# A change to a kernel

A Trainium2 kernel in raw Bass. Each change is traced through the code before it is run; then its result is given, and at the end why.

## The inputs

From the reference program:

~~~python
D_MODEL = 2048
BATCH = 1
SEQ = 256
DEPTH = 1
CHUNK = 64
D_MIX = D_MODEL
N_GROUPS = 4
GROUP_W = D_MIX // N_GROUPS
HEAD_DIM = 64
A_HEADS = GROUP_W // HEAD_DIM
A_HEAD_DIM = HEAD_DIM
A_LORA_W = 64
A_LORA_A = 64
A_LORA_G = 128
A_GN_EPS = A_HEAD_DIM * 1e-5
B_HEADS = GROUP_W // HEAD_DIM
B_HEAD_DIM = HEAD_DIM
IDX_HEADS = 4
IDX_DIM = 64
TOPK_MAX = 256
Q_BLOCK = 128
C_HEADS = GROUP_W // HEAD_DIM
C_HEAD_DIM = HEAD_DIM
LEFT_CHUNKS = 8
REL_CLIP = 256
D_HEADS = GROUP_W // HEAD_DIM
D_KEY_DIM = HEAD_DIM // 2
D_VAL_DIM = HEAD_DIM
RET_GN_EPS = 1e-5
D_FF = 256 * ((8 * D_MODEL // 3 + 255) // 256)
CONV_W = 3
LN_EPS = 1e-5
DEEPNORM_ALPHA = (2 * DEPTH) ** 0.25
DEEPNORM_BETA = (8 * DEPTH) ** -0.25
A_SPLITS = (GROUP_W, GROUP_W, GROUP_W, A_LORA_W, A_LORA_A, A_LORA_G)
B_SPLITS = (GROUP_W, B_HEAD_DIM, B_HEAD_DIM, IDX_HEADS * IDX_DIM, IDX_DIM, IDX_HEADS)
C_SPLITS = (GROUP_W, GROUP_W, GROUP_W)
A_COLS = sum(A_SPLITS)
B_COLS = sum(B_SPLITS)
def setup_inputs(seed: int = 0) -> dict:
    key = jax.random.key(seed)
    ks = iter(jax.random.split(key, 32))
    nrm = lambda shape, scale: jax.random.normal(next(ks), shape, F32) * scale
    L = DEPTH
    return {
        'x': nrm((BATCH, SEQ, D_MODEL), 1.0),
        'c': nrm((BATCH, D_MODEL), 1.0),
        'w_mod': nrm((L, D_MODEL, 6 * D_MODEL), 0.2 * D_MODEL ** -0.5),
        'b_mod': nrm((L, 6 * D_MODEL), 0.01),
        'w_in': nrm((L, D_MODEL, N_IN), D_MODEL ** -0.5),
        'rwkv_mu': jax.random.uniform(next(ks), (L, A_COLS), F32),
        'rwkv_w0': jax.random.uniform(next(ks), (L, GROUP_W), F32, -6.0, 1.0),
        'rwkv_w2': nrm((L, A_LORA_W, GROUP_W), 0.1 * A_LORA_W ** -0.5),
        'rwkv_a0': nrm((L, GROUP_W), 0.1),
        'rwkv_a2': nrm((L, A_LORA_A, GROUP_W), 0.1 * A_LORA_A ** -0.5),
        'rwkv_g2': nrm((L, A_LORA_G, GROUP_W), A_LORA_G ** -0.5),
        'rwkv_kk': 0.85 + nrm((L, GROUP_W), 0.05),
        'rwkv_ka': 1.0 + nrm((L, GROUP_W), 0.05),
        'rwkv_rk': nrm((L, A_HEADS, A_HEAD_DIM), 0.1),
        'rwkv_ln_g': 1.0 + nrm((L, GROUP_W), 0.02),
        'rwkv_ln_b': nrm((L, GROUP_W), 0.02),
        'chunk_rel_bias': nrm((L, C_HEADS, 2 * REL_CLIP + 1), 0.1),
        'w_out': nrm((L, D_MIX, D_MODEL), DEEPNORM_BETA * D_MIX ** -0.5),
        'ln1_g': 1.0 + nrm((L, D_MODEL), 0.02),
        'ln1_b': nrm((L, D_MODEL), 0.02),
        'w_up': nrm((L, D_MODEL, 2 * D_FF), D_MODEL ** -0.5),
        'conv_w': nrm((L, CONV_W, D_FF), CONV_W ** -0.5),
        'conv_b': nrm((L, D_FF), 0.02),
        'w_down': nrm((L, D_FF, D_MODEL), DEEPNORM_BETA * D_FF ** -0.5),
        'ln2_g': 1.0 + nrm((L, D_MODEL), 0.02),
        'ln2_b': nrm((L, D_MODEL), 0.02),
    }
def setup_inputs(seed=0):
    import zlib
    import numpy as np
    out = dict(_drawn_inputs(seed))
    spreads = {}
    factors = {'b_mod': 3.5,
     'rwkv_w2': 8.0,
     'rwkv_a0': 8.0,
     'rwkv_a2': 8.0,
     'rwkv_kk': 8.0,
     'rwkv_ka': 7.767,
     'rwkv_ln_g': 25.128,
     'rwkv_ln_b': 26.469,
     'chunk_rel_bias': 41.836,
     'ln1_g': 2.714,
     'ln1_b': 2.771,
     'conv_b': 8.0,
     'ln2_g': 22.997,
     'ln2_b': 22.07}
    for name, (base, spread) in spreads.items():
        noise = np.random.default_rng([zlib.crc32(name.encode()), seed]).standard_normal(out[name].shape)
        drawn = base * np.exp(spread * noise) if base else spread * noise
        out[name] = jnp.asarray(drawn.astype(out[name].dtype))
    for name, factor in factors.items():
        out[name] = (out[name] * factor).astype(out[name].dtype)
    return out
~~~

## The kernel

This version passes the check below. Parts that the changes do not touch are left out, as marked.

~~~python
import concourse.bass as bass
from concourse import mybir
from contextlib import ExitStack
D, T, P = 2048, 256, 128
KT = D // P
CHUNK, HD = 64, 64
GW = 512
HEADS = GW // HD
D_FF = 256 * ((8 * D // 3 + 255) // 256)
FT = D_FF // P
A_COLS, B_COLS, C_COLS, D_COLS = 3 * GW + 256, GW + 2 * HD + 4 * 64 + 64 + 4, 3 * GW, 2 * 256 + 2 * GW
B0, C0, D0 = A_COLS, A_COLS + B_COLS, A_COLS + B_COLS + C_COLS
# ... lines 13 to 17 left out
TOPK = T // 4
RING = 4
AHEAD = 3
FIRST_RING = 8
N_IN_BLOCKS, N_OUT_BLOCKS, N_UP, N_DOWN_BLOCKS = 12, 4, D_FF // 512, 4
CH_IN = KT // 2
CH_DOWN = FT // 2
ROW1_LAST = RING + 2
N0_OUT = N_IN_BLOCKS * CH_IN - CH_IN // 2
N0_UP = N0_OUT + N_OUT_BLOCKS * CH_IN
N0_DOWN = N0_UP + 2 * N_UP * CH_IN
N_ALL = N0_DOWN + N_DOWN_BLOCKS * CH_DOWN
MOD_W = 1024
MOD_PARTS = 6 * D // MOD_W
MODS_IN = (MOD_PARTS - 2) * KT
MOD_LAPS = 4 * KT // FIRST_RING + (MODS_IN - 4 * KT) // RING
# ... lines 34 to 44 left out
RW = ["turn", "gram"] + [f"{s}{l}" for l in range(1, LEVELS + 1) for s in ("ld", "dx")] + \
# ... lines 46 to 48 left out
UNITS = HEADS // 2
# ... lines 50 to 56 left out
def chunk_at(n):
    g, i = divmod(n, GROUP_CHUNKS)
    if g < GROUPS:
        b = [K_BLOCK, K_BLOCK, LORA, R_BLOCK, R_BLOCK, V_BLOCK, V_BLOCK][i]
        return (b, 4 * g, 4) if b == LORA else (b, 4 * g + 2 * (i in (1, 4, 6)), 2)
    if n < 4 * CH_IN:
        return QI_BLOCK, 4 * (n - GROUPS * GROUP_CHUNKS), 4
    if n < 5 * CH_IN + 4:
        return (4, 2 * (n - 4 * CH_IN), 2) if n < 5 * CH_IN else (5, 4 * (n - 5 * CH_IN), 4)
    b, j = divmod(n + 4, CH_IN)
    return b, 2 * j, 2
DONE_IN = {23: K_BLOCK, 24: LORA, 26: R_BLOCK, 28: V_BLOCK, 32: QI_BLOCK} | \
          {40: 4, 44: 5, 52: 6, 60: 7, 74: 8, 76: 9, 84: 10, 92: 11}
DONE_AT = {b: n for n, b in DONE_IN.items()}
MIXED = {K_BLOCK: 0, LORA: 4, R_BLOCK: 6, V_BLOCK: 10}
EARLY = [10, 14]
ROW1_OUT = RING
SETUP = {(23, 1): "squares", (24, 1): "norms", (26, 0): "lora gates", (25, 0): "inverse", (25, 1): "widen", (26, 1): "spread",
         (29, 1): "lora", (30, 1): "cumulate", (31, 1): "hats", (32, 0): "masks"}
# ... lines 76 to 83 stand in the diff
    return (k // len(RW), RW[k % len(RW)]) if 0 <= k < UNITS * len(RW) else (None, "")
def finish_step(n, half):
    u, stage = rw_stage(n, half)
    if u and stage in FINISH:
        return u - 1, FINISH.index(stage)
    k = 2 * (n - RW_TO) + half
    return (UNITS - 1, k) if 0 <= k < 4 else (None, None)
def mix_step(n, half):
    a = 2 * (n - AT_FROM) + half
    return MIX[a] if 0 <= a < len(MIX) else (None, 0)
def mods_at(n, half):
    if n < RW_FROM:
        return int(n >= FIRST_CHUNKS and half == 1)
# ... lines 97 to 109 stand in the diff
        stage = (k - 2 * RW_FROM) % len(RW)
        free = k < 2 * (RW_FROM - 5) or (3 <= stage <= 12 if k < 2 * RW_TO else k < 2 * AT_FROM + 4)
        if part <= 6 and q >= (part + 1) * KT and free:
            turns[divmod(k, 2)] = part
            part += 1
        q += mods_at(*divmod(k, 2))
    assert part == 7 and q == MODS_IN - KT, (part, q)
    return turns
def step(names, name, u):
    return u * len(names) + names.index(name) + 1
def encoder_layer(nc, x, c, w_mod, b_mod, w_in, rwkv_mu, rwkv_w0, rwkv_w2, rwkv_a0, rwkv_a2, rwkv_g2,
                  rwkv_kk, rwkv_ka, rwkv_rk, rwkv_ln_g, rwkv_ln_b, chunk_rel_bias, w_out, ln1_g, ln1_b,
                  w_up, conv_w, conv_b, w_down, ln2_g, ln2_b, const_f, const_b, out):
    f32, f32r, bf16 = mybir.dt.float32, mybir.dt.float32r, mybir.dt.bfloat16
    ALU, ACT, AX = mybir.AluOpType, mybir.ActivationFunctionType, mybir.AxisListType
# ... lines 125 to 138 left out
    ACC, LATE = sb("ACC", [P, 2, MOD_W], 96), sb("LATE", [P, MOD_W], 139)
# ... lines 140 to 164 left out
    PB, PTB = sb("PB", [P, 2, 384], 147), sb("PTB", [P, 2, 384], 150)
    SC, RL, SEL = sb("SC", [P, 384], 153), sb("RL", [P, 2, T], 154.5), sb("SEL", [P, 384], 156.5, bf16)
    STD, BIA = sb("STD", [P, 2, 384], 157.25), sb("BIA", [P, HEADS, T], 160.25)
# ... lines 168 to 193 left out
    IDENT, ONES, HEADS2, FLIP = cf("ident"), cf("ones"), cf("heads2"), cf("flip")
# ... lines 195 to 205 left out
    with ExitStack() as ctx:
# ... lines 207 to 209 left out
        MM = ctx.enter_context(nc.psum_tensor("M", [P, 4, 512], f32))
        G, M = [GG[:, i, :] for i in range(4)], [MM[:, i, :] for i in range(4)]
        raw_in = [sem(f"raw_in{i}") for i in range(RING)]
        mod_in = [sem(f"mod_in{i}") for i in range(FIRST_RING)]
        hi_done, lo_done = sem("hi_done"), sem("lo_done")
        w_used = sem("w_used")
        evac = [sem("evac_even"), sem("evac_odd")]
        mod_done, mod_sum, mod_col = sem("mod_done"), sem("mod_sum"), sem("mod_col")
# ... lines 218 to 232 left out
        at_s, at_max, at_exp, at_turn, at_pt, at_pv, at_y = (sem("at_" + n) for n in
                                                            ("s", "max", "exp", "turn", "pt", "pv", "y"))
        ret_s, ret_m, ret_pv, ret_y, d_done = (sem("ret_" + n) for n in ("s", "m", "pv", "y", "done"))
        y_pe, y_hi, y_lo = sem("y_pe"), sem("y_hi"), sem("y_lo")
        gb_dve, gb_pe, gb_act = sem("gb_dve"), sem("gb_pe"), sem("gb_act")
# ... lines 238 to 252 left out
        def raw_count(n):
            double = sum(1 for m in range(n % RING, min(n + 1, N0_OUT), RING) if chunk_at(m)[0] == 5)
            return 16 * (n // RING + 1 + double)
        RAW_SHIFT = raw_count(N0_OUT) - 16 * (N0_OUT // RING + 1)
# ... lines 257 to 294 left out
        def _(sp):
# ... lines 296 to 317 left out
            def load_bias():
                sp.wait_ge(a_done, 1)
                sp.dma_start(BIA[:, :, :], bass.AP(tensor=chunk_rel_bias.tensor, offset=129,
                                                   ap=[[1, P], [513, HEADS], [1, T]])).then_inc(bias_in, 16)
            for n in range(N0_OUT):
                b, kt, kts = chunk_at(n)
                if n == 0:
                    sp.wait_ge(mod_done, 10)
                if n >= RING:
                    sp.wait_ge(w_used if n - RING < WHOLE else lo_done, n - RING + 1)
                if n == FIRST_CHUNKS:
                    sp.wait_ge(mod_done, 4 * KT - 4)
# ... lines 330 to 347 left out
                if n == AT_FROM + AHEAD:
                    load_bias()
            with sp.Fori(0, N_OUT_BLOCKS) as b:
                for j in range(CH_IN):
                    sp.wait_ge(lo_done, b * CH_IN + (N0_OUT + j - RING + 1))
                    sp.dma_start(RAW[:, j % RING, :, :], wo[:, 2 * j:2 * j + 2, ds(b * 512, 512)])\
                      .then_inc(raw_in[j % RING], 16)
            with sp.Fori(0, N_UP) as i:
                for j in range(2 * CH_IN):
                    half, jj = divmod(j, CH_IN)
# ... lines 358 to 378 left out
        def _(pool):
# ... lines 380 to 383 left out
            for q in range(4 * KT):
                m, t = divmod(q, KT)
                if q >= FIRST_RING:
                    pool.wait_ge(mod_done, q - FIRST_RING + 1)
# ... lines 388 to 390 left out
            def parts(first, last, turn):
                with pool.Fori(first, last) as m:
                    for t in range(KT):
                        pool.wait_ge(mod_done, m * KT + (turn * KT + t - RING + 1))
# ... lines 395 to 398 left out
            def last_of_in(ts):
                for t in ts:
                    pool.wait_ge(mod_done, 9 * KT + t - RING + 1)
                    pool.dma_start(MODR[:, t % RING, :], wm[:, t, 9 * MOD_W:10 * MOD_W]).then_inc(mod_in[t % RING], 16)
            b_row = lambda at: b_mod[0:1, at * P:at * P + D].rearrange("a (s n) -> a s n", s=2)
            pool.wait_ge(at_y, 2)
# ... lines 405 to 410 left out
            def last_parts(i, ks):
                for k in ks:
                    pool.wait_ge(mod_done, i * 8 + (MODS_IN + k - RING + 1))
# ... lines 414 to 431 left out
            pool.wait_ge(gb_act, 8)
# ... lines 433 to 437 left out
        def _(act):
            def split_hi(n):
                if n < WHOLE or n >= N_ALL:
                    return
                s = n % RING
                act.wait_ge(raw_in[s], raw_count(n))
                if RING <= n < N_ALL - ROW1_LAST + RING:
                    act.wait_ge(w_used, n - RING + 1)
                if n < N0_OUT and chunk_at(n)[0] == 5:
                    act.activation(narrow(WHI, s), narrow(RAW, s), ACT.Copy).then_inc(hi_done, 1)
                else:
                    act.activation(split_weights(n)[0], RAW[:, s, :, :], ACT.Copy).then_inc(hi_done, 1)
# ... lines 450 to 462 left out
            for n in range(AHEAD):
                split_hi(n)
            for kt in range(KT):
                if kt and kt % 4 == 0:
                    for n in range((kt // 4 - 1) * GROUP_CHUNKS, kt // 4 * GROUP_CHUNKS):
                        split_hi(n + AHEAD)
                act.wait_ge(h_new, kt + 1)
                act.activation(HHI[:, kt, :], XT[:, kt, :], ACT.Copy).then_inc(h_hi, 1)
            def evac_in(b):
# ... lines 472 to 486 left out
                elif b == 5:
                    act.activation(DUP[0:64, :, :], IDENT[0:64, 0:64].unsqueeze(1).broadcast_to((64, 2, 64)), ACT.Copy)
# ... lines 489 to 544 left out
            def rwkv(u, stage):
                def pe():
                    act.wait_ge(rw_pe, step(RW, stage, u))
                if stage == "turn":
                    pe()
                    odd = IDENT[:, 1:P:2].rearrange("p (b t) -> p t b", t=2).unsqueeze(2).broadcast_to((P, 2, 4, 32))
# ... lines 551 to 586 left out
                    act.activation(SA[:, :], M[0][:, 0:128], ACT.Copy).then_inc(rw_act, 1)
                elif stage == "y1":
                    pe()
                    act.activation(YA[:, 1, u * P:u * P + 64], M[2][:, 0:64], ACT.Copy)
                    act.activation(YA[:, 1, u * P + 64:(u + 1) * P], M[3][:, 0:64], ACT.Copy).then_inc(rw_act, 1)
            def head_norm(part, y, squares, s, count):
                if part == 0:
                    act.wait_ge(centred, count)
                    act.activation(squares, y, ACT.Square).then_inc(squared, 1)
                else:
                    act.wait_ge(var_sum, count)
                    act.activation(RS[:, s], S2[:, s], ACT.Sqrt).then_inc(std_done, 1)
            def indexer(i):
                act.wait_ge(ix_pe, i + 1)
                if i >= 2:
# ... lines 602 to 610 stand in the diff
                    for t, (a, b) in enumerate([(0, 128), (128, 384)]):
                        k = g * 16 + t * 8 + h
# ... lines 613 to 624 stand in the diff
                    for t in range(2):
                        act.activation(YD[:, t, :], M[2 + t][:, :], ACT.Copy).then_inc(ret_y, 1)
            def norm_d(part, late=False):
                if part == 0 or late:
                    head_norm(part, YD[:, :, :], YSQ[:, :, :], slice(0, 16), UNITS + 1)
            def y_bank(k):
                return G[k % 2] if k < BESIDE else M[k % 2]
            def y_tiles(k):
                act.wait_ge(y_pe, k + 1)
                r = ORDER[k]
                act.activation(HHI[:, 2 * r:2 * r + 2, :], y_bank(k)[:, :], ACT.Copy).then_inc(y_hi, 1)
            due = None, None
            for n in range(FIRST_CHUNKS, N0_OUT):
                for half in range(2):
                    u, f = due
                    if f in (0, 1):
                        head_norm(f, YA[:, :, u * P:(u + 1) * P], YSU[:, :, :], slice(4 * u, 4 * u + 4), u + 1)
                    if half == 1:
                        split_hi(n + AHEAD)
                    u, stage = rw_stage(n, half)
                    kind, a = mix_step(n, half)
                    if (n, half) in SETUP:
                        setup(SETUP[n, half])
                    elif stage:
                        rwkv(u, stage)
                    elif kind == "indexer":
# ... lines 651 to 657 stand in the diff
                        split_hi(N0_OUT + AHEAD)
                        norm_d(a)
                    if (n, half) in TURNED:
                        y_tiles(ORDER.index(TURNED[n, half]))
                    due = finish_step(n, half)
                if n == DONE_AT[5]:
                    act.wait_ge(vw_pe, 1)
                    act.activation(BK[:, :, :], G[3][:, :], ACT.Copy).then_inc(evac[1], 1)
                    turned = G[2][:, :].rearrange("p (w t n) -> p w t n", w=2, t=2)
                    act.activation(BVW[:, :, 0:64], turned[:, 0, :, 64:128], ACT.Copy)
                    act.activation(BVW[:, :, 64:68], turned[:, 1, :, 64:68], ACT.Copy).then_inc(evac[1], 1)
                if n == DONE_AT[10] - 1:
                    act.wait_ge(a_done, 1)
                if n + 1 < N0_OUT and n + 1 in DONE_IN:
                    evac_in(DONE_IN[n + 1])
            norm_d(1, late=True)
            split_hi(N0_OUT + 1 + AHEAD)
            evac_in(N_IN_BLOCKS - 1)
            for n in range(N0_OUT + 2, N0_OUT + 6):
                split_hi(n + AHEAD)
            y_tiles(6)
            y_tiles(7)
            for i, nb in enumerate((2, 3, 0, 1)):
                act.wait_ge(gb_pe, i + 1)
                act.activation(GB1[:, nb * 512:(nb + 1) * 512], M[nb][:, :], ACT.Identity, bias=ONES[:, 0:1]).then_inc(gb_act, 1)
            for n in range(N0_OUT + 6, N0_UP - AHEAD):
                split_hi(n + AHEAD)
            for t in range(2):
                act.wait_ge(ln_var, t + 1)
                act.activation(MV[:, 4 * t + 2:4 * t + 3], MV[:, 4 * t + 1:4 * t + 2], ACT.Sqrt,
                               bias=EPS[:, 0:1]).then_inc(ln_std, 1)
                if t == 0:
                    for n in range(N0_UP, N0_UP + AHEAD):
                        split_hi(n)
# ... lines 692 to 696 left out
            for r in range(1, 8, 2):
# ... lines 698 to 713 left out
                if kt in EARLY:
                    split_hi(N0_UP + AHEAD + EARLY.index(kt))
# ... lines 716 to 718 left out
            def up_block(i, early=0):
                for j in range(2 * CH_IN):
                    if j >= early:
                        split_hi_at((j + AHEAD) % RING, i * (2 * CH_IN // RING) + (N0_UP + j + AHEAD) // RING,
                                    i * (2 * CH_IN) + (N0_UP + j + AHEAD))
# ... lines 724 to 748 left out
            for n in range(N0_DOWN, N_ALL):
                split_hi(n + AHEAD)
# ... lines 751 to 753 left out
                if n == N0_DOWN + 2:
                    act.wait_ge(w_used, N0_DOWN)
                    for nb in range(4):
                        act.activation(GB2[:, nb * 512:(nb + 1) * 512], G[nb][:, :], ACT.Identity, bias=ONES[:, 0:1]).then_inc(gb_act, 1)
# ... lines 758 to 762 left out
        def _(dve):
# ... lines 764 to 769 left out
            def split_lo(n):
# ... lines 771 to 774 left out
                if n < N0_OUT and chunk_at(n)[0] == 5:
# ... lines 776 to 784 left out
            def mod_add(m, t):
                q = m * KT + t
                s, w, landed = mod_slot(q)
                dve.wait_ge(mod_in[s], landed)
                a, ck = ACC[:, m % 2, :] if m < 9 else LATE[:, :], CC[:, t:t + 1]
                if t == 0:
                    if 2 <= m < 9:
                        dve.wait_ge(mod_sum, m - 1)
                    ins = dve.tensor_scalar(a, w, ck, None, ALU.mult)
                else:
                    dve.wait_ge(mod_done, q)
                    ins = dve.scalar_tensor_tensor(a, w, ck, a, ALU.mult, ALU.add)
                ins.then_inc(mod_done, 1)
            def mod_cols(m):
                dve.wait_ge(mod_sum, m + 1)
                if m < GROUPS:
                    two = lambda a: a[:, 0:32].rearrange("p (s k) -> p s k", s=2)[:, :, 4 * m:4 * m + 4]
                    dve.tensor_tensor(two(MC), M[3][:, 0:8].rearrange("p (s k) -> p s k", s=2), two(BMC), ALU.add)\
                       .then_inc(mod_col, 1)
                    return
                at = slice(8 * m + 16, 8 * m + 24)
                dve.tensor_tensor(MC[:, at], M[3][:, 0:8], BMC[:, at], ALU.add)\
                   .then_inc(mod_col, 1)
# ... lines 808 to 812 left out
            for t in range(KT):
                mod_add(0, t)
# ... lines 815 to 827 left out
            for g in range(GROUPS):
                mod_add(g + 1, 0)
                mod_cols(g)
# ... lines 831 to 833 left out
                mod_add(g + 1, 1)
                for kt in range(4 * g, 4 * g + 4):
                    h_split(kt, 0)
                if g == 0:
                    for n in range(AHEAD):
                        split_lo(n)
                if g < GROUPS - 1:
                    for t in range(MODS_BESIDE_H, KT):
                        mod_add(g + 1, t)
                        if t % 2:
                            split_lo(g * GROUP_CHUNKS + t // 2 - 1 + AHEAD)
# ... lines 845 to 904 left out
            def rwkv(u, stage):
# ... lines 906 to 915 left out
                if stage == "gram":
# ... lines 917 to 921 left out
                    eye = IDENT[:, 0:P:2].rearrange("p (b t) -> p t b", t=2).unsqueeze(2).broadcast_to((P, 2, 4, 32))
# ... lines 923 to 939 left out
                elif stage.startswith("dx"):
# ... lines 941 to 1013 left out
            def indexer(i):
# ... lines 1015 to 1019 left out
                t, h = divmod(i, 4)
                a, w = 128 * t, P * (t + 1)
                sc = SC[:, a:a + w]
                dve.wait_ge(ix_act, i + 1)
                if h:
                    dve.wait_ge(ix_dve, i)
                dve.scalar_tensor_tensor(sc, RL[:, i % 2, 0:w], W4[:, i:i + 1],
                                         sc if h else CBT[:, CB["band"] + a:CB["band"] + a + w],
                                         ALU.mult, ALU.add).then_inc(ix_dve, 1)
            def best_keys(rnd):
                t, r = divmod(rnd, TOPK // 8)
                sc = SC[:, 128 * t:128 * t + P * (t + 1)]
                if r == 0:
                    dve.wait_ge(ix_dve, 4 * t + 4)
                mark(dve.max(T8, sc))
                settle()
                mark(dve.match_replace(sc, T8, sc, TAKEN))
                settle()
# ... lines 1038 to 1055 stand in the diff
                    settle()
                    o = M[3][:, :].rearrange("p (h t n) -> p h t n", h=4, t=2)
                    for t in range(2):
                        ins = dve.tensor_tensor(
                            YG[2 - g][:, t, h0 * HD:(h0 + 4) * HD].rearrange("p (h n) -> p h n", n=HD),
                            o[:, :, t, :], bc(REC[:, 8 * t + h0:8 * t + h0 + 4], (P, 4, HD)), ALU.mult)
                    ins.then_inc(at_y, 1)
            def retention(a):
                for h in range(2 * a, min(2 * a + 2, HEADS)):
                    dve.wait_ge(ret_s, h + 1)
                    if h >= 2:
                        dve.wait_ge(ret_pv, h - 1)
                    dve.tensor_tensor(STD[:, h % 2, :], M[h % 2][:, 0:384], cb("ret", 384), ALU.mult)\
                       .then_inc(ret_m, 1)
            def norm_d(part):
# ... lines 1071 to 1084 left out
            for n in range(FIRST_CHUNKS, N0_OUT):
                for half in range(2):
                    for _ in range(mods_at(n, half)):
                        mod_add(*divmod(q, KT))
                        q += 1
                    ld = rw_stage(n, half)[1].startswith("ld")
                    if half == 1 and not ld:
                        split_lo(n + AHEAD)
                    if last_turn is not None:
                        mod_cols(last_turn)
                    last_turn = turns.get((n, half))
                    u, stage = rw_stage(n, half)
                    kind, a = mix_step(n, half)
                    if (n, half) in SETUP:
                        setup(SETUP[n, half])
                    elif stage:
                        rwkv(u, stage)
                    elif kind == "indexer":
# ... lines 1103 to 1109 stand in the diff
                        norm_d(a)
                    if half == 1 and ld:
                        split_lo(n + AHEAD)
# ... lines 1113 to 1121 stand in the diff
                if n == AT_FROM - 1:
                    gate_a()
                if n + 1 < N0_OUT and n + 1 in DONE_IN:
                    evac_in(DONE_IN[n + 1])
            split_lo(N0_OUT + AHEAD)
            norm_d(1)
            split_lo(N0_OUT + 1 + AHEAD)
            norm_d(2)
            evac_in(N_IN_BLOCKS - 1)
            split_lo(N0_OUT + 2 + AHEAD)
            settle()
            dve.wait_ge(evac[1], EV[11])
            dve.tensor_tensor(YD[:, :, :], YD[:, :, :], DG[:, :, :], ALU.mult).then_inc(d_done, 1)
            dve.wait_ge(brow_in, 16)
            dve.wait_ge(mod_done, MODS_IN - KT)
# ... lines 1137 to 1139 left out
            split_lo(N0_OUT + 3 + AHEAD)
            y_tiles(6)
            y_tiles(7)
            def layer_stats(t):
                dve.bn_aggr(MV[:, 4 * t:4 * t + 2], BST[:, 24 * t:24 * t + 24]).then_inc(ln_var, 1)
            def normalise(t, cols):
                return dve.tensor_scalar(X1[:, t, cols], X1[:, t, cols], MV[:, 4 * t:4 * t + 1],
                                         MV[:, 4 * t + 3:4 * t + 4], ALU.subtract, ALU.mult)
            def row_std(t):
                dve.wait_ge(ln_std, t + 1)
                mean, rstd = MV[:, 4 * t:4 * t + 1], MV[:, 4 * t + 3:4 * t + 4]
                mark(dve.reciprocal(rstd, MV[:, 4 * t + 2:4 * t + 3]))
                settle()
                dve.scalar_tensor_tensor(NMR[:, t:t + 1], mean, -1.0, rstd, ALU.mult, ALU.mult).then_inc(ln_shift, 1)
                if t == 1:
                    normalise(1, slice(0, D // 2)).then_inc(zn_done, 1)
            for b in range(N_OUT_BLOCKS):
# ... lines 1157 to 1169 stand in the diff
                    settle()
                    mark(dve.tensor_tensor(SHB, SHB, MC[:, SH2:SH2 + KT], ALU.add))
                at = slice(b * 512, (b + 1) * 512)
                for t in range(2):
                    if last and t == 0:
                        dve.wait_ge(row0_done, 1)
                    else:
                        dve.wait_ge(w_used, N0_OUT + (b + 1) * CH_IN)
                    mark(dve.tensor_tensor(ZT1[:, :], G[2 * (b % 2) + t][:, :], GB1[:, at], ALU.mult))
                    settle()
                    mark(dve.scalar_tensor_tensor(X1[:, t, at], XR[:, t, at], ALPHA, ZT1[:, :], ALU.mult, ALU.add))
                    settle()
                    dve.bn_stats(BST[:, t * 24 + b * 6:t * 24 + b * 6 + 6], X1[:, t, at]).then_inc(evac[b % 2], 1)
                    if last:
                        dve.wait_ge(evac[0], EV1[0])
# ... lines 1185 to 1227 left out
            def up_block(i, mods, early=0):
                own[0], own[1] = n_own, i * OWN_UP
                for j in range(2 * CH_IN):
                    if j >= early:
                        split_lo_at((j + AHEAD) % RING, i * (2 * CH_IN) + (N0_UP + j + AHEAD))
# ... lines 1233 to 1236 left out
                    if mods and j % 2:
# ... lines 1238 to 1240 left out
                        dve.wait_ge(mod_done, i * 8 + (MODS_IN + k - 9))
                        a = ACC2[k % 2][:, :]
                        dve.scalar_tensor_tensor(a, MODR2[:, k % RING, :], CC4[:, k // 2:k // 2 + 1], a,
                                                 ALU.mult, ALU.add).then_inc(mod_done, 1)
                    if j == 0:
                        if mods:
                            dve.wait_ge(mod_done, i * 8 + (MODS_IN - 8))
# ... lines 1248 to 1301 left out
            for b in range(N_DOWN_BLOCKS):
                for j in range(CH_DOWN):
                    n = N0_DOWN + b * CH_DOWN + j
                    split_lo(n + AHEAD)
# ... lines 1306 to 1313 left out
                if b == 0:
                    dve.wait_ge(gb_act, 8)
# ... lines 1316 to 1348 left out
        def _(pe):
# ... lines 1350 to 1369 left out
            def mod_reduce(acc):
                for q in range(8):
                    ins = mm(M[3][:, q:q + 1], acc[:, q * P:(q + 1) * P], ONES[:, 0:1],
                             start=True, stop=True)
                ins.then_inc(mod_sum, 1)
            pe.wait_ge(cf_in, 16)
            pe.wait_ge(prow_in, 16 * 13)
            for g, n in enumerate((122, 120, 96)):
                pe.transpose(M[g][:, 0:n], PROW[0:n, g, :], IDENT[0:n, 0:n]).then_inc(pcol_pe, 1)
            pe.wait_ge(x_in, 32)
            for r in range(8):
                if r >= 4:
                    pe.wait_ge(xt_act, r - 3)
                for q in range(4):
                    kt, t = 2 * r + q // 2, q % 2
                    ins = pe.transpose(G[r % 4][:, q * P:(q + 1) * P], X0[:, t, kt * P:(kt + 1) * P], IDENT)
                ins.then_inc(xt_pe, 1)
            def first_parts(ms):
                for m in ms:
                    pe.wait_ge(mod_done, (m + 1) * KT)
                    if m:
                        pe.wait_ge(mod_col, m)
                    mod_reduce(ACC[:, m % 2, :])
# ... lines 1393 to 1432 left out
            def setup(what):
# ... lines 1434 to 1464 left out
                elif what == "spread":
                    pe.wait_ge(kn_wide, 1)
                    for i in range(2):
                        for q in range(2):
                            for t in range(2):
                                c = t * 8 + 2 * (2 * i + q)
                                ins = mm(M[3 - i][:, q * T + t * P:q * T + (t + 1) * P],
                                         KWIDE[:, c:c + 2, :].rearrange("p h n -> p (h n)"), IDENT,
                                         start=True, stop=True)
                        ins.then_inc(kn_pe, 1)
            def rwkv(u, stage):
# ... lines 1476 to 1482 left out
                if stage == "turn":
# ... lines 1484 to 1488 left out
                    for q, src in enumerate((BH, KH)):
                        for i in range(2):
                            pe.transpose(M[2][:, (2 * q + i) * P:(2 * q + i + 1) * P], src[:, i * P:(i + 1) * P], IDENT)
                    for i in range(2):
                        pe.transpose(M[3][:, i * P:(i + 1) * P], PA[:, 8 + u, i * P:(i + 1) * P], IDENT)
# ... lines 1494 to 1506 left out
                elif stage.startswith("ld"):
# ... lines 1508 to 1517 left out
                    for q in pieces:
                        a = inv if l == LEVELS else block_half(inv, 1)
                        ins = pe.transpose(turned_bank(l)[:, q * P:(q + 1) * P], a[:, q * P:(q + 1) * P], IDENT)
                    ins.then_inc(rw_flip, 1)
                    return
                elif stage.startswith("dx"):
# ... lines 1524 to 1574 left out
                        mm(M[2 + h][:, 0:64], ET[:, prob(h, 1), :], SA[:, hc])
                        ins = mm(M[2 + h][:, 0:64], FTR[:, prob(h, 1), :],
                                 VTA[:, 1, u * P + h * 64:u * P + h * 64 + 64], stop=True)
                ins.then_inc(rw_pe, 1)
            def gate_a():
                pe.wait_ge(rw_act, UNITS * len(RW_ACT))
                pe.wait_ge(lnab_in, 48)
                for t in range(2):
                    mm(M[t][:, :], PA[:, 13, t * P:(t + 1) * P], G2[:, :], start=True, stop=True).then_inc(a_gate, 1)
            def indexer(i):
                t, h = divmod(i, 4)
                if i == 0:
                    pe.wait_ge(a_done, 1)
                if i >= 2:
                    pe.wait_ge(ix_act, i - 1)
# ... lines 1590 to 1599 stand in the diff
                        pe.wait_ge(ix_act, 8)
                        pe.wait_ge(late_in, 16)
                        pe.wait_ge(bias_in, 16)
                    if g == 1 and h == 0:
                        pe.wait_ge(sel_done, 2)
                    for j in range(2):
                        o = M[j]
                        if g == 1:
                            mm(o[:, 0:384], IDB, SEL[:, :], start=True)
                            mm(o[:, 0:384], cb("slope", i=h + j), cb("dist", 384))
                        else:
                            mm(o[:, 0:384], IDB, cb("band", 384), start=True)
                            mm(o[:, 0:128], BIA[:, h + j, 0:128], FLIP)
                            mm(o[:, 128:256], BIA[:, h + j, 128:256], FLIP)
                            mm(o[:, 256:384], BIA[:, h + j, 0:128], FLIP)
                    kk = 0 if g == 1 else h // 2
                    for j in range(2):
                        mm(M[j][:, 0:128], q_[rows[j], h // 2, 0:128], k_[rows[j], kk, 0:128])
# ... lines 1618 to 1634 stand in the diff
                    vals = [BVW[:, t, 0:64] for t in range(2)] if g == 1 else \
                        [CV[:, t, hh * HD:(hh + 1) * HD] for t in range(2)]
                    o = M[3][:, (hh % 4) * P:(hh % 4 + 1) * P]
                    mm(o[:, 0:64], PTB[:, i % 2, 0:128], vals[0], start=True, stop=True)
                    mm(o[:, 64:128], PTB[:, i % 2, 128:256], vals[0], start=True)
                    mm(o[:, 64:128], PTB[:, i % 2, 256:384], vals[1], stop=True).then_inc(at_pv, 1)
            def retention(a):
                if a == 0:
                    pe.wait_ge(at_exp, 16)
                    pe.wait_ge(at_pt, 16)
                    pe.wait_ge(at_y, 4)
                    pe.wait_ge(evac[0], EV[10])
                    pe.wait_ge(evac[1], EV[9])
                for h in range(2 * a, min(2 * a + 2, HEADS)):
                        if h >= 2:
# ... lines 1650 to 1655 left out
                for hh in range(max(2 * a - 2, 0), 2 * a):
                        pe.wait_ge(ret_m, hh + 1)
                        hc, st = slice(hh * HD, (hh + 1) * HD), STD[:, hh % 2, :]
# ... lines 1659 to 1665 left out
            def y_tiles(k):
# ... lines 1667 to 1672 left out
                if r in (2, 3, 4):
                    pe.wait_ge(at_y, {4: 2, 2: 3, 3: 4}[r])
                for q in range(4):
                    kt, t = 2 * r + q // 2, q % 2
                    y = YG[kt // 4][:, t, (kt % 4) * P:(kt % 4 + 1) * P]
                    ins = pe.transpose(y_bank(k)[:, q * P:(q + 1) * P], y, IDENT)
                ins.then_inc(y_pe, 1)
            turns = mod_turns()
            for n in range(N0_OUT):
                if n <= FIRST_CHUNKS and n % GROUP_CHUNKS == 0:
                    first_parts((n // GROUP_CHUNKS,))
                for half in range(2):
                    w_in_half(n, half)
                    if (n, half) == (DONE_AT[5], 0):
# ... lines 1687 to 1690 left out
                        for t in range(2):
                            at = slice(t * P, (t + 1) * P)
                            pe.transpose(G[2][:, at], KV[:, at], IDENT)
                            ins = pe.transpose(G[2][:, T + t * P:T + t * P + 68], KIW[0:68, at], IDENT[0:68, 0:68])
                        ins.then_inc(vw_pe, 1)
                    if (n, half) in turns:
                        m = turns[n, half]
                        if n >= RW_TO:
                            pe.wait_ge(rw_act, UNITS * len(RW_ACT))
                        pe.wait_ge(mod_done, (m + 1) * KT)
                        pe.wait_ge(mod_col, m)
                        mod_reduce(ACC[:, m % 2, :])
                    u, stage = rw_stage(n, half)
                    kind, a = mix_step(n, half)
                    if (n, half) in SETUP:
                        setup(SETUP[n, half])
                    elif stage:
                        rwkv(u, stage)
                    elif kind == "indexer":
# ... lines 1710 to 1716 stand in the diff
                        norm_d(a)
                    if (n, half) in TURNED:
                        y_tiles(ORDER.index(TURNED[n, half]))
                if n == RW_TO:
                    gate_a()
            def gate_rows(banks, acc, nbs=range(4)):
                for nb in nbs:
                    mm(banks[nb][:, :], ONES, acc[nb // 2][:, nb % 2 * 512:nb % 2 * 512 + 512], start=True, stop=True)\
                        .then_inc(gb_pe, 1)
            def w_out_chunks(b, js):
                for j in js:
                    if j == 0:
                        pe.wait_ge(evac[b % 2], EV0[b % 2] + 2 * (b // 2))
                    pe.wait_ge(lo_done, N0_OUT + b * CH_IN + j + 1)
                    for kk in range(2):
                        kt = 2 * j + kk
                        ins = tm(j % RING, kk, kt, out_pair(b), kt == 0, kt == KT - 1)
                    ins.then_inc(w_used, 1)
            pe.wait_ge(y_lo, BESIDE)
            w_out_chunks(0, range(6))
            pe.wait_ge(d_done, 1)
            y_tiles(6)
            y_tiles(7)
            pe.wait_ge(gb_dve, 1)
            gate_rows(M, [ACC[:, 1, :], ACC[:, 0, :]], (2, 3))
            pe.wait_ge(y_lo, 8)
# ... lines 1743 to 1756 stand in the diff
                    for kk in range(2):
                        kt = 2 * j + kk
                        ins = tm(j % RING, kk, kt, out_pair(N_OUT_BLOCKS - 1), False, kt == KT - 1, ts=[t])
                    if t == 1:
                        ins.then_inc(w_used, 1)
                if t == 0:
                    ins.then_inc(row0_done, 1)
            pe.wait_ge(gb_act, 4)
            def x_tiles(r, ts=range(2)):
                if ts[-1] == 0:
                    pe.wait_ge(zn_act, 1)
                else:
                    pe.wait_ge(*((zn_done, 1) if r < 4 else (zn_act, 3)))
                if r >= 4:
                    pe.wait_ge(*((h_odd, r // 2 - 1) if r % 2 else (h_new, KT + r // 2 - 1)))
                for kt in (2 * r, 2 * r + 1):
                    for t in ts:
                        q = kt % 2 * 2 + t
                        ins = pe.transpose(M[r % 4][:, q * P:(q + 1) * P], X1[:, t, kt * P:(kt + 1) * P], IDENT)
# ... lines 1776 to 1810 left out
            pe.wait_ge(mod_done, MOD_PARTS * KT)
# ... lines 1812 to 1824 left out
            for b in range(N_DOWN_BLOCKS):
                i, bb = divmod(b, 2)
# ... lines 1827 to 1839 left out
def _constants():
# ... lines 1841 to 1865 left out
    for h in range(HEADS):
# ... lines 1867 to 1872 left out
def kernel(**inputs):
# ... lines 1874 to 1880 left out
    for name, a in [(n, inputs[n]) for n in _INS] + [("const_f", const_f), ("const_b", const_b)]:
        a = _np.ascontiguousarray(a)
        arrays[f"in_{name}_dram"] = a
        args.append(nc.dram_tensor(f"in_{name}_dram", a.shape, _mybir.dt.from_np(a.dtype), kind="ExternalInput").ap())
    args.append(nc.dram_tensor("out_0_dram", (1, T, D), _mybir.dt.float32, kind="ExternalOutput").ap())
# ... lines 1886 to 1888 left out
~~~

## The check

Each version is built for the chip and then run in the instruction-level simulator with its race detector on. The run must end, and the outputs must be finite and agree with the reference within bounds. A version can fail by a data race, a semaphore race, a deadlock, NaN or inf, wrong values, a read of memory that it has not written, or a refusal by the build. The simulator fills memory that was never written with NaN and refuses most reads of bytes that still belong to an earlier tile.

## Change 1, to the kernel above

~~~diff
--- before.py
+++ after.py
@@ -76,8 +76,9 @@
 RW_FROM = 33
 RW_TO = RW_FROM + UNITS * len(RW) // 2
 AT_FROM = RW_TO + 2
-MIX = [("indexer", i) for i in range(4)] + [("attention", i) for i in range(2 * (HEADS + 2))] + \
-      [("retention", i) for i in range(5)] + [("norm", 0)]
+MIX = [("indexer", i) for i in range(4)] + [("attention", 0), ("", 0)] + \
+      [("attention", i) for i in range(1, 2 * HEADS + 2)] + [("retention", i) for i in range(5)] + [("norm", 0)]
+RANKS = {("indexer", 2): (0, 1), ("indexer", 3): (2, 3)} | {("attention", i): (2 * i + 4, 2 * i + 5) for i in range(6)}
 FINISH = ["sa0", "state", "rhs1", "y1"]
 def rw_stage(n, half):
     k = 2 * (n - RW_FROM) + half
@@ -97,13 +98,14 @@
     if n < RW_TO:
         u, stage = rw_stage(n, half)
         spare = u == 0 and stage in FINISH or u == UNITS - 1 and stage in ("rhs0", "sa1")
-        return int(stage in ("turn", "ld3", "ld4") or stage.startswith("dx") or spare)
+        return int(stage in ("turn", "ld3", "ld4", "ld5") or stage.startswith("dx") or spare)
     if AT_FROM + 2 <= n < AT_FROM + 6:
         return 0
-    return (2 if (n, half) in ((AT_FROM + 1, 0), (AT_FROM + 1, 1)) else 1) if AT_FROM <= n < AT_FROM + 15 else 0
+    return int(AT_FROM <= n < AT_FROM + 15 and n != AT_FROM + 1)
 TURNED = {(85, 0): 0, (86, 0): 1, (89, 0): 4, (89, 1): 2, (90, 0): 5, (90, 1): 3}
 ORDER = list(TURNED.values()) + [6, 7]
 BESIDE = len(TURNED)
+LATE_SUMS = [5, 6, 7, 10, 11, 12, 13, 14, 15, 18, 19, 20, 21, 22, 23, 24]
 def mod_turns():
     turns, part, q = {}, 4, 4 * KT + MODS_BESIDE_H
     for k in range(2 * N_IN_BLOCKS * CH_IN):
@@ -602,9 +604,9 @@
                     act.wait_ge(ix_dve, i - 1)
                 w = P * (i // 4 + 1)
                 act.activation(RL[:, i % 2, 0:w], M[i % 2][:, 0:w], ACT.Relu).then_inc(ix_act, 1)
-            def attention(g, h):
-                if h < HEADS:
-                    i = g * HEADS + h
+            def attention(i):
+                g, h = divmod(i, HEADS)
+                if g < 2:
                     act.wait_ge(at_max, i + 1)
                     if i >= 2:
                         act.wait_ge(at_turn, i - 1)
@@ -613,12 +615,11 @@
                         ins = act.activation(PB[:, i % 2, a:b], M[i % 2][:, a:b], ACT.Exp,
                                              bias=NM[:, 2 * h + t:2 * h + t + 1], accum_out=SUM[:, k:k + 1])
                     ins.then_inc(at_exp, 1)
-                if 1 <= h <= HEADS:
-                    i = g * HEADS + h - 1
-                    act.wait_ge(at_turn, i + 1)
-                    if i >= 2:
-                        act.wait_ge(at_pv, i - 1)
-                    act.activation(PTB[:, i % 2, :], M[2][:, 0:384], ACT.Copy).then_inc(at_pt, 1)
+                if 1 <= i <= 2 * HEADS:
+                    act.wait_ge(at_turn, i)
+                    if i >= 3:
+                        act.wait_ge(at_pv, i - 2)
+                    act.activation(PTB[:, (i - 1) % 2, :], M[2][:, 0:384], ACT.Copy).then_inc(at_pt, 1)
             def retention(a):
                 if a == 4:
                     act.wait_ge(ret_pv, HEADS)
@@ -651,7 +652,7 @@
                         indexer(2 * a)
                         indexer(2 * a + 1)
                     elif kind == "attention":
-                        attention(*divmod(a, HEADS + 2))
+                        attention(a)
                     elif kind == "retention":
                         retention(a)
                     elif kind == "norm":
@@ -1038,18 +1039,19 @@
                 if r == TOPK // 8 - 1:
                     dve.tensor_scalar(SEL[:, 128 * t:128 * t + P * (t + 1)], sc, TAKEN, -BIG,
                                       ALU.not_equal, ALU.mult).then_inc(sel_done, 1)
-            def attention(g, h):
-                if h < HEADS and h % 2 == 0:
-                    dve.wait_ge(at_s, g * HEADS + h + 2)
+            def attention(i):
+                g, h = divmod(i, HEADS)
+                if g < 2 and h % 2 == 0:
+                    dve.wait_ge(at_s, i + 2)
                     for t, (a, b) in enumerate([(0, 128), (128, 384)]):
                         ins = dve.tensor_reduce(NM[:, 2 * h + t:2 * h + t + 3:2], MM[:, 0:2, a:b], AX.X, ALU.max,
                                                 negate=True)
                     ins.then_inc(at_max, 2)
-                if h in (5, 9):
-                    h0 = h - 5
-                    dve.wait_ge(at_pv, g * HEADS + h0 + 4)
-                    if g or h0:
-                        dve.wait_ge(at_y, 2 * g + h0 // 4)
+                if i >= 5 and i % 4 == 1:
+                    g, h0 = divmod(i - 5, HEADS)
+                    dve.wait_ge(at_pv, i - 1)
+                    if i > 5:
+                        dve.wait_ge(at_y, (i - 5) // 4)
                     rec, sums = (a.rearrange("p (t h) -> p t h", t=2)[:, :, h0:h0 + 4]
                                  for a in (REC, SUM[:, 16 * g:16 * g + 16]))
                     mark(dve.reciprocal(rec, sums))
@@ -1103,7 +1105,7 @@
                         indexer(2 * a)
                         indexer(2 * a + 1)
                     elif kind == "attention":
-                        attention(*divmod(a, HEADS + 2))
+                        attention(a)
                     elif kind == "retention":
                         retention(a)
                     elif kind == "norm":
@@ -1113,9 +1115,8 @@
                     u, f = finish_step(n, half)
                     if u is not None:
                         finish(u, f)
-                    if kind == "attention" and a < TOPK // 8:
-                        best_keys(2 * a)
-                        best_keys(2 * a + 1)
+                    for rnd in RANKS.get((kind, a), ()):
+                        best_keys(rnd)
                     if turned is not None:
                         y_tiles(ORDER.index(turned))
                     turned = TURNED.get((n, half))
@@ -1157,13 +1158,12 @@
                 last = b == N_OUT_BLOCKS - 1
                 for j in range(4 * (b == 0), CH_IN - AHEAD * last):
                     split_lo(N0_OUT + b * CH_IN + j + AHEAD)
-                    if 0 <= b * CH_IN + j - 5 < KT:
-                        mod_add(9, b * CH_IN + j - 5)
-                    if b == 2 and j == 6:
-                        mod_cols(7)
+                    if b * CH_IN + j in LATE_SUMS:
+                        mod_add(9, LATE_SUMS.index(b * CH_IN + j))
                 dve.wait_ge(gb_act, 4)
                 dve.wait_ge(lnp_in, 32)
                 if last:
+                    mod_cols(7)
                     dve.wait_ge(mod_col, 8)
                     mark(dve.tensor_tensor(SCG, PCOL[:, PR["ln1_g"]:PR["ln1_g"] + KT], MC[:, SC2:SC2 + KT], ALU.mult))
                     mark(dve.tensor_tensor(SHB, PCOL[:, PR["ln1_b"]:PR["ln1_b"] + KT], MC[:, SC2:SC2 + KT], ALU.mult))
@@ -1590,10 +1590,10 @@
                 w = P * (t + 1)
                 mm(M[h % 2][:, 0:w], BQI[rows[h % 2], h // 2, t * P:(t + 1) * P], BK[rows[h % 2], 1, 0:w],
                    start=True, stop=True).then_inc(ix_pe, 1)
-            def attention(g, h):
+            def attention(i):
+                g, h = divmod(i, HEADS)
                 q_, k_ = (CQ, CK) if g == 0 else (BQ, BK)
-                if h < HEADS and h % 2 == 0:
-                    i = g * HEADS + h
+                if g < 2 and h % 2 == 0:
                     if i:
                         pe.wait_ge(at_exp, i)
                     else:
@@ -1618,17 +1618,16 @@
                     for j in range(2):
                         mm(M[j][:, 128:384], q_[rows[j], h // 2, 128:256], k_[rows[j], kk, 0:256], stop=True)\
                             .then_inc(at_s, 1)
-                if 1 <= h <= HEADS:
-                    i = g * HEADS + h - 1
-                    pe.wait_ge(at_exp, i + 1)
-                    if i >= 1:
-                        pe.wait_ge(at_pt, i)
+                if 1 <= i <= 2 * HEADS:
+                    pe.wait_ge(at_exp, i)
+                    if i >= 2:
+                        pe.wait_ge(at_pt, i - 1)
                     for b in range(3):
-                        ins = pe.transpose(M[2][:, b * P:(b + 1) * P], PB[:, i % 2, b * P:(b + 1) * P], IDENT)
+                        ins = pe.transpose(M[2][:, b * P:(b + 1) * P], PB[:, (i - 1) % 2, b * P:(b + 1) * P], IDENT)
                     ins.then_inc(at_turn, 1)
-                if h >= 2:
-                    hh = h - 2
-                    i = g * HEADS + hh
+                if i >= 2:
+                    i = i - 2
+                    g, hh = divmod(i, HEADS)
                     pe.wait_ge(at_pt, i + 1)
                     if hh % 4 == 0:
                         pe.wait_ge(at_y, i // 4) if i else pe.wait_ge(mod_col, 7)
@@ -1710,7 +1709,7 @@
                         indexer(2 * a)
                         indexer(2 * a + 1)
                     elif kind == "attention":
-                        attention(*divmod(a, HEADS + 2))
+                        attention(a)
                     elif kind == "retention":
                         retention(a)
                     elif kind == "norm":
@@ -1743,14 +1742,10 @@
             gate_rows(M, [ACC[:, 1, :], ACC[:, 0, :]], (0, 1))
             w_out_chunks(0, (6, 7))
             for b in range(1, N_OUT_BLOCKS):
-                if b == 2:
-                    w_out_chunks(b, range(5))
-                    pe.wait_ge(mod_done, MODS_IN)
-                    pe.wait_ge(gb_act, 4)
-                    mod_reduce(LATE[:, :])
-                    w_out_chunks(b, range(5, CH_IN))
-                    continue
                 w_out_chunks(b, range(CH_IN - ROW1_OUT * (b == N_OUT_BLOCKS - 1)))
+            pe.wait_ge(mod_done, MODS_IN)
+            pe.wait_ge(gb_act, 4)
+            mod_reduce(LATE[:, :])
             for t in range(2):
                 for j in range(CH_IN - ROW1_OUT, CH_IN):
                     pe.wait_ge(lo_done, N0_UP - CH_IN + j + 1)
~~~

### Trace

1. The hunks, in order.
- Tables: `MIX` is rebuilt with a blank slot and one attention chain, and `RANKS` is new. `mods_at` gains "ld5" and loses adds at AT_FROM+1. `LATE_SUMS` is new.
- ACT, DVE and PE `attention(i)`: flat index over both groups. They touch PB, PTB, NM, SUM, M[0..3] and the at_* semaphores.
- DVE `best_keys`: starts earlier, through `RANKS`. It touches SC, T8, SEL and sel_done.
- DVE w_out loop: `mod_add(9, ..)` follows `LATE_SUMS`, and `mod_cols(7)` moves to `last`.
- PE: `mod_reduce(LATE)` moves behind the first chunks of block 3.

2. Mod counts. The old tail gave 2 (n=AT_FROM) + 4 (AT_FROM+1) + 18 (AT_FROM+6..+14) = 24. The new tail gives 20. "ld5" adds one per unit, which is 4 over 4 units. The total is unchanged, so `q == MODS_IN - KT` = 144 still holds if LEVELS is at least 5. Adds come no later than before through RW_TO, so parts 4..6 find their turns no later. The reduce is placed only after q has counted all adds of its part, so `pe.wait_ge(mod_done, (m + 1) * KT)` waits on DVE work already issued.

3. Attention on PE. Step 0 scores heads 0,1. Step 1 transposes i=0 after at_exp 1. Step 2 waits at_exp 2, scores heads 2,3, transposes i=1 after at_exp 2 and at_pt 1, and does PV of i=0 after at_pt 1. On ACT, step 1 waits at_max 2 and gives at_exp 2, then copies M[2] after at_turn 1. No cycle appears there.

4. The group seam, i=8. PE waits at_exp 8 (ACT step 7) and sel_done 2. `RANKS` gives rounds 0,1 at indexer 2, 2,3 at indexer 3, and 4..15 at attention 0..5. That is 16 rounds, with round 15 at step 5, so the wait is met. DVE then rewrites NM for h=0 only after at_s 10, which follows at_exp 8. That orders the write after the old bias reads.

5. The end, i=17. PE does PV of i=15 (at_pv 16). DVE does `divmod(12, 8)` = (1, 4), waits at_pv 16 and at_y 3, and gives at_y 4. ACT step 16 copies the last transpose and gives at_pt 16. `retention(0)` waits at_exp 16, at_pt 16 and at_y 4, all reached. At i=4, PE step 6 needs at_y 1, which DVE step 5 gives after at_pv 4 from PE step 5.

6. Early ranking. Does round 0 touch scores still being added? It reads SC[0:128] after ix_dve 4, while indexer 4..7 write SC[128:384]. The ranges are disjoint. Round 8 waits ix_dve 8, given at indexer slot 3.

7. Late part. `LATE_SUMS` has 16 entries, the last at 24 (b=3, j=0). PE needs lo_done through N0_OUT+28 for its first four chunks of block 3, and DVE's split at b=3, j=0 supplies that. PE then waits mod_done 160 and reduces into M[3] after gb_act 4. DVE's remaining splits reach N0_OUT+31 and need w_used up to N0_OUT+28, which PE gives before the reduce. `mod_cols(7)` then meets mod_sum 8. The next M[3] write is in x_tiles, behind zn_act and ln_var, which DVE issues after `dve.wait_ge(mod_col, 8)`. This closes. The tenant after LATE at 139 KiB is not printed.

8. Length of `MIX`. Old: 4 + 20 + 5 + 1 = 30, with norm at index 29, an odd half. New: 4 + 2 + 17 + 5 + 1 = 29, with norm at index 28. So norm moves from (AT_FROM+14, 1) to (AT_FROM+14, 0). Does anything depend on that half? On ACT the norm branch reads `split_hi(N0_OUT + AHEAD)` and then `norm_d(a)`. That is split_hi(95), since N0_OUT = 96 - 4 = 92. It must follow split_hi(94), issued at n=91 under `if half == 1: split_hi(n + AHEAD)`, which stands before the step.

9. Where is AT_FROM? len(RW) is not fully printed. hi_done is one counter in chunk order, so in the passing code norm must sit at (91, 1), the only slot of the loop at or after split_hi(94). Then 2*(91-AT_FROM)+1 = 29 gives AT_FROM = 77, RW_TO = 75 and len(RW) = 21. `AT_FROM + 15` = 92 = N0_OUT agrees with the bound in `mods_at`. After the change norm is at (91, 0), and split_hi(95) is issued before split_hi(94).

10. The waits of split_hi(95) at (91, 0). raw_in[3] needs SP's load of 95, which waits lo_done 92. DVE's split_lo(91) at n=88 gives that, so it lands. Next comes `act.wait_ge(w_used, n - RING + 1)` = 92, because 95 lies in the guarded range. The 92nd w_used belongs to chunk 91, which PE works in `w_in_half(91, 0)` and `w_in_half(91, 1)`. Its increment line is left out, but a chunk is finished only by its second half.

11. Can PE reach `w_in_half(91, 1)`? At (91, 0) PE first runs its `norm_d(0)`. Its body is left out, but the only PE call is this one, and the printed tail after the loop shows no variance matmul. The product that meets ACT's `act.wait_ge(var_sum, count)` therefore lies in this call. It needs the squares, which ACT writes in `head_norm(0)` with `.then_inc(squared, 1)`. ACT issues that only after split_hi(95).

12. The cycle: ACT at split_hi(95) waits for w_used 92. PE, before `w_in_half(91, 1)`, waits for squared. ACT is in order and cannot reach the Square. In the old placing PE had passed `w_in_half(91, 1)` before norm, so the wait was met.

13. If the hidden PE body did not wait there, the count would still be off. The hi_done increment meant for chunk 94 would come from 95, so DVE's split_lo(94) could read slot 2 before its high part is written. That would be a race, met only if the hang is absent.

14. Weighing: the attention chain, ranking and late sum close on printed lines. The one-slot shift of norm puts a wait for chunk 91's completion ahead of the Square that PE needs before finishing chunk 91. This holds on every schedule, and the forecast is a hang. The hidden lines for w_used and PE's norm are the remaining doubt.

Verdict before the run: it deadlocks (chance of passing: 8 in 100).

### Result

The version failed with a data race.

~~~text
RaceCondition: Single-core race (core 0)
WRITE(WHI_50) without proper synchronization with prior op READ(WHI_50) which is DVE instruction #543, but this WRITE is only synchronized with DVE instructions through #540.
Prior Instruction I-3839 : DVE TensorTensor wait:S[hi_done]>=95 out=[dt.float32r@WLO_51_set+2048:[[4096, 128], [1, 1024]]] in=[dt.float32@RAW_49_set+2048:[[4096, 128], [1, 1024]], dt.float32@WHI_50_set+2048:[[4096, 128], [1, 1024]]] op=AluOpType.subtract  update:S[lo_done]++1
Current Instruction I-2034 : ACT Activation wait:S[w_used]>=91 out=[dt.float32r@WHI_50_set+2048:[[4096, 128], [1, 1024]]] in=[dt.float32@RAW_49_set+2048:[[4096, 128], [1, 1024]], 0, 1, 0] func=ActivationFunctionType.Copy  update:S[hi_done]++1
~~~

## Trying a fix

Steps 8, 9 and 13 found it: DVE's wait `hi_done>=95` belongs to `split_lo(94)` and is met by chunk 95; ACT's `w_used>=91` is `split_hi(94)`, writing slot 2 late. The 29-entry `MIX` is at fault; a blank before retention restores both old slots.

~~~diff
--- before.py
+++ after.py
@@ -78,5 +78,6 @@
 AT_FROM = RW_TO + 2
 MIX = [("indexer", i) for i in range(4)] + [("attention", 0), ("", 0)] + \
-      [("attention", i) for i in range(1, 2 * HEADS + 2)] + [("retention", i) for i in range(5)] + [("norm", 0)]
+      [("attention", i) for i in range(1, 2 * HEADS + 2)] + [("", 0)] + \
+      [("retention", i) for i in range(5)] + [("norm", 0)]
 RANKS = {("indexer", 2): (0, 1), ("indexer", 3): (2, 3)} | {("attention", i): (2 * i + 4, 2 * i + 5) for i in range(6)}
 FINISH = ["sa0", "state", "rhs1", "y1"]
~~~

`MIX` has 30 entries again, so norm falls at (91, 1), behind `split_hi(94)`, and `hi_done` counts chunks in order. Retention starts at (89, 0) as before; attention and `RANKS` keep their new slots, and the blank runs nothing. The later `mod_reduce(LATE[:, :])` may lie beyond where the failed run stopped. Its waits close on printed lines, but the next tenant of the bytes at 139 is not printed, so a second race there is the main risk. Chance of passing: 82 in 100.

The patched version passed the check.

The run confirms that the patched version passes the whole check; it was not run on a chip. The blank cures the fault: ACT splits 94 before 95 again, and no wait is added. It gives up one half-step of the shorter schedule, so retention and norm keep their old slots. `split_hi(N0_OUT + AHEAD)` still hangs on the norm entry, so a later change that moves norm off (91, 1) would need that line moved too.

## Why change 1 failed

`hi_done` is one counter that names no chunk, so it stands for chunks only while ACT splits them in number order. That rule comes from the code. Before the change the odd half of norm protected it: `if half == 1` ran the loop's split first.

A chip could be harmed. The Trainium skill's page on the architecture says engines run independently and synchronise only through semaphores. DVE could subtract the slot's older high part, giving a wrong low part for chunk 94.

The trace in hindsight. Steps 8 and 9 were right on the order of the splits. Step 13 described the reported race, but ranked it behind a hang.

Step 11 drew a conclusion that the printed lines do not support. From "the printed tail after the loop shows no variance matmul" it concluded that the product "therefore lies in this call", and step 12 built a cycle on that. The message refutes the cycle: DVE's wait was met before chunk 94 was split, so `split_hi(95)` had passed its own wait for `w_used` 92. Either PE does not wait for the squares in that call, or the count reaches 92 before the second half of chunk 91, against step 10; the printed lines do not say which. Step 14 then said that the hang holds "on every schedule", though its key wait was never seen, as its own last sentence concedes.

The race rested mostly on printed lines: `.then_inc(hi_done, 1)` and the loop order giving 95 before 94. DVE's wait on `hi_done` stands in a part left out, as does any count for chunks below `WHOLE`, but neither needs an assumption about PE's norm. That fault deserved first rank. The patched version has neither the race nor the order that step 12 needed.

To carry over. When a change moves an entry of a schedule table to another slot, find every chunk split hung on that entry and check that the engine that raises the counter still issues its chunks in number order, because a shared counter such as `hi_done` cannot tell 95 from 94. Rank a fault that rests almost wholly on printed lines above one whose central wait is only guessed.
